# A change to a kernel

A Trainium2 kernel in Tile. Each change is traced through the code before it is run; then its result is given, and at the end why.

## The inputs

From the reference program:

~~~python
D_MODEL = 1024
BATCH = 1
SEQ = 512
DEPTH = 2
GRID_W = 64
CTX_LEN = 256
MIX_WIDTH = D_MODEL
RET_WIDTH = MIX_WIDTH // 2
POOL_WIDTH = MIX_WIDTH - RET_WIDTH
RET_HEADS = 4
RET_HEAD_DIM = RET_WIDTH // RET_HEADS
RET_CHUNK = 128
POOL_WINDOWS = (2, 4, 8, 16)
POOL_GROUPS = len(POOL_WINDOWS)
POOL_GROUP_DIM = POOL_WIDTH // POOL_GROUPS
IN_PROJ_WIDTH = 4 * RET_WIDTH + POOL_WIDTH
IN_PROJ_SPLITS = (RET_WIDTH, 2 * RET_WIDTH, 3 * RET_WIDTH, 4 * RET_WIDTH)
N_GROUPS = 4
EXPERTS_PER_GROUP = 8
N_EXPERTS = N_GROUPS * EXPERTS_PER_GROUP
TOP_K = 2
EXPERT_FF = D_MODEL // 2
MOE_BLOCK = 128
ROPE_BASE = 10000.0
NORM_EPS = 1e-6
kernel_name = "hybrid_retention_pool_hmoe_dit"
_drawn_inputs = setup_inputs
def setup_inputs(seed: int = 0) -> dict:
    key = jax.random.key(seed)
    ks = jax.random.split(key, 24)
    f32 = jnp.float32
    def nrm(k, shape, scale):
        return jax.random.normal(k, shape, f32) * scale
    gamma0 = 1.0 - 2.0 ** (-5.0 - np.arange(RET_HEADS, dtype=np.float32))
    logit0 = jnp.asarray(np.log(gamma0 / (1.0 - gamma0)), f32)
    return {
        "x": nrm(ks[0], (BATCH, SEQ, D_MODEL), 1.0),
        "c": nrm(ks[1], (BATCH, D_MODEL), 1.0),
        "ctx": nrm(ks[2], (BATCH, CTX_LEN, D_MODEL), 1.0),
        "c_ctx": nrm(ks[3], (D_MODEL,), 1.0),
        "ada_w": nrm(ks[4], (DEPTH, D_MODEL, 6 * D_MODEL), 0.5 * D_MODEL ** -0.5),
        "ada_b": nrm(ks[5], (DEPTH, 6 * D_MODEL), 0.02),
        "norm1_g": 1.0 + nrm(ks[6], (DEPTH, D_MODEL), 0.1),
        "w_in": nrm(ks[7], (DEPTH, D_MODEL, IN_PROJ_WIDTH), D_MODEL ** -0.5),
        "decay_fwd": logit0[None, :] + nrm(ks[8], (DEPTH, RET_HEADS), 0.05),
        "decay_bwd": logit0[None, :] + nrm(ks[9], (DEPTH, RET_HEADS), 0.05),
        "pool_w": nrm(ks[10], (DEPTH, POOL_GROUPS, POOL_GROUP_DIM, POOL_GROUP_DIM), POOL_GROUP_DIM ** -0.5),
        "pool_scale": 1.0 + nrm(ks[11], (DEPTH, POOL_WIDTH), 0.1),
        "w_out": nrm(ks[12], (DEPTH, MIX_WIDTH, D_MODEL), MIX_WIDTH ** -0.5),
        "norm2_g": 1.0 + nrm(ks[13], (DEPTH, D_MODEL), 0.1),
        "router_g_w": nrm(ks[14], (DEPTH, D_MODEL, N_GROUPS), D_MODEL ** -0.5),
        "router_g_b": nrm(ks[15], (DEPTH, N_GROUPS), 0.01),
        "router_e_w": nrm(ks[16], (DEPTH, D_MODEL, N_EXPERTS), D_MODEL ** -0.5),
        "router_e_b": nrm(ks[17], (DEPTH, N_EXPERTS), 0.01),
        "exp_w_gate": nrm(ks[18], (DEPTH, N_EXPERTS, D_MODEL, EXPERT_FF), D_MODEL ** -0.5),
        "exp_w_up": nrm(ks[19], (DEPTH, N_EXPERTS, D_MODEL, EXPERT_FF), D_MODEL ** -0.5),
        "exp_w_down": nrm(ks[20], (DEPTH, N_EXPERTS, EXPERT_FF, D_MODEL), EXPERT_FF ** -0.5),
        "final_norm_g": 1.0 + nrm(ks[21], (D_MODEL,), 0.1),
    }
def setup_inputs(seed=0):
    import zlib
    import numpy as np
    out = dict(_drawn_inputs(seed))
    spreads = {}
    factors = {'router_g_b': 32.017, 'router_e_b': 6.64}
    for name, (base, spread) in spreads.items():
        noise = np.random.default_rng([zlib.crc32(name.encode()), seed]).standard_normal(out[name].shape)
        drawn = base * np.exp(spread * noise) if base else spread * noise
        out[name] = __import__('jax').numpy.asarray(drawn.astype(out[name].dtype))
    for name, factor in factors.items():
        out[name] = (out[name] * factor).astype(out[name].dtype)
    return out
~~~

## The kernel

This version passes the check below. Parts that the changes do not touch are left out, as marked.

~~~python
import math
from contextlib import ExitStack
import concourse.bass as bass
import concourse.tile as tile
from concourse import mybir
from concourse._compat import with_exitstack
F32 = mybir.dt.float32
F16 = mybir.dt.float16
BF16 = mybir.dt.bfloat16
I32 = mybir.dt.int32
U32 = mybir.dt.uint32
AF = mybir.ActivationFunctionType
ALU = mybir.AluOpType
AX = mybir.AxisListType
ET = mybir.EngineType
D = 1024
NLAT = 512
NCTX = 256
DEPTH = 2
H = 4
KC = 8
NE = 32
FF = 512
CAP = 96
WS = 64.0
IWS = 1.0 / WS
VS = 1024.0
EPS = 1e-6
KSC = 128.0 ** -0.5
WINS = (2, 4, 8, 16)
# ... lines 31 to 36 stand in the diff
@with_exitstack
def kernel_body(ctx: ExitStack, tc: tile.TileContext, a: dict, out: bass.AP):
    nc = tc.nc
    pc = ctx.enter_context(tc.tile_pool(name="const", bufs=1))
    pg = ctx.enter_context(tc.tile_pool(name="g", bufs=NG))
    prw = ctx.enter_context(tc.tile_pool(name="r", bufs=NR))
    pw = ctx.enter_context(tc.tile_pool(name="w", bufs=10))
    ps_ = ctx.enter_context(tc.tile_pool(name="s", bufs=6))
    pp = ctx.enter_context(tc.tile_pool(name="p", bufs=8, space=bass.MemoryType.PSUM))
    pd = ctx.enter_context(tc.tile_pool(name="d", bufs=1, space=bass.MemoryType.DRAM))
    ctx.enter_context(tc.manual_schedule())
    def G(shape, dt, name):
        return pg.tile(shape, dt, name=name, tag="G")
    def R(shape, dt, name):
        return prw.tile(shape, dt, name=name, tag="R")
    def W(shape, dt, name="wt"):
        return pw.tile(shape, dt, name=name, tag="W")
    def S(shape, dt=F32, name="st"):
        return ps_.tile(shape, dt, name=name, tag="S")
    def P(shape, name="pt"):
        return pp.tile(shape, F32, name=name, tag="P")
    V, A, Q, T = nc.vector, nc.scalar, nc.gpsimd, nc.tensor
    modr = [pd.tile([4, 2, D], F32, name=f"modr{l}") for l in range(DEPTH)]
    xs = [pd.tile([6 * 128, D], F32, name=f"xs{l}") for l in range(DEPTH)]
    items = []
    def ada_item(l, s, c):
        if s == 0:
            return ("ada", l, s, c), a["ada0"][l, c], [128, 4, 512]
        return ("ada", l, s, c), a["ada_w"][l, :, 2048:4096].rearrange("(p c) f -> p c f", c=KC)[:, c, :], [128, 2048]
    def mod_item(l, sec, q):
        return ("mod", l, sec, q), a["ada_w"][l, :, sec * D:(sec + 1) * D].rearrange(
            "(p c) f -> p c f", c=KC)[:, 2 * q:2 * q + 2, :], [128, 2, D]
    def win_item(l, g, hf):
        return ("win", l, g, hf), a["w_in"][l, g, hf * 512:(hf + 1) * 512, :].rearrange(
            "(c p) f -> p c f", p=128), [128, 4, 512]
    def wout_item(l, n, hf):
        return ("wout", l, n, hf), a["w_out"][l, hf * 512:(hf + 1) * 512, n * 512:(n + 1) * 512].rearrange(
            "(c p) f -> p c f", p=128), [128, 4, 512]
    def exp_item(l, e, m, hf):
        if m < 2:
            src = a[("exp_w_gate", "exp_w_up")[m]][l, e, hf * 512:(hf + 1) * 512, :].rearrange(
                "(c p) f -> p c f", p=128)
            return ("exp", l, e, m, hf), src, [128, 4, 512]
        src = a["exp_w_down"][l, e, hf * 256:(hf + 1) * 256, :].rearrange("(c p) f -> p c f", p=128)
        return ("exp", l, e, m, hf), src, [128, 2, 1024]
    MATS = [4, 0, 1, 2, 3]
    pk = [ada_item(0, 1, c) for c in range(KC)] + [ada_item(1, 0, c) for c in range(KC)]
    mk = [mod_item(0, s, q) for s in (4, 5) for q in range(4)]
    ada_plan = [[[] for _ in range(20)]]
    for n in ADA_PE:
        ada_plan[0][n].append(pk.pop(0))
    for n in ADA_DVE:
        ada_plan[0][n].append(mk.pop(0))
    assert not pk and not mk
    mk = [(1, s, q) for s in range(2, 6) for q in range(4)]
    ada_plan.append([[mod_item(*mk[n - 4])] if n > 3 else [] for n in range(20)])
    for l in range(DEPTH):
        if l:
            items += [win_item(l, g, hf) for g in (4, 0) for hf in range(2)]
        else:
            for n in (0, 1, "w0", 2, 3, "w1", 4, 5, 6, 7):
                items.append(win_item(0, 4, int(n[1])) if isinstance(n, str) else ada_item(0, 0, n))
        for n in range(20):
            mi, sub = divmod(n, 4)
            if sub < 2 and l <= mi < 4:
                items.append(win_item(l, MATS[mi + 1], sub))
            if mi == 4 and sub >= 2:
                items.append(wout_item(l, 0, sub - 2))
            items += ada_plan[l][n]
        items += [wout_item(l, 1, 0), wout_item(l, 1, 1)]
        ex = [exp_item(l, e, m, hf) for e in range(NE) for m in range(3) for hf in range(2)]
        items += ex[:2]
        items += ex[2:]
    st = {"nl": 0, "ng": 0, "depth": 4}
    raws = {}
    def pump():
        while st["nl"] < len(items) and st["nl"] - st["ng"] < st["depth"]:
            key, src, shape = items[st["nl"]]
            t = R(shape, F32, "raw")
            nc.sync.dma_start(out=t, in_=src)
            raws[key] = t
            st["nl"] += 1
    def get(*key):
        assert items[st["ng"]][0] == key, (items[st["ng"]][0], key)
        if key not in raws:
            st["depth"] = max(st["depth"], 1)
            pump()
        t = raws.pop(key)
        st["ng"] += 1
        return t
    cf = pc.tile([128, a["cf"].shape[1]], F32, name="cf")
    cvt = pc.tile([128, 80], F32, name="cv")
# ... lines 129 to 131 left out
    sel = pc.tile([128, KC, 32], F32, name="sel")
# ... lines 133 to 138 left out
    for j in range(2):
        t = G([128, 2, D], F32, "x")
        nc.sync.dma_start(out=t, in_=x_src[j * 256:(j + 1) * 256, :].rearrange("(t p) d -> p t d", p=128))
        xt.append(t)
    nc.sync.dma_start(out=cf[:, 0:CF0], in_=a["cf"][:, 0:CF0])
    st["depth"] = 5
# ... lines 145 to 154 left out
    iot32 = cslice(32)
# ... lines 156 to 164 left out
    par = pc.tile([128, a["par"].shape[1]], F32, name="par")
# ... lines 166 to 170 left out
    ones_c = pc.tile([128, 1], F32, name="ones_c")
    V.memset(ones_c, 1.0 / 128.0)
    mhalf = pc.tile([128, 8], F32, name="mhalf")
    V.memset(mhalf, -0.5)
    ones32 = pc.tile([128, 32], F32, name="ones32")
    V.memset(ones32, 1.0)
    ones16 = pc.tile([128, 128], F16, name="ones16")
    V.memset(ones16, 1.0)
    tri16 = pc.tile([128, 128], F16, name="tri16")
    zero16 = pc.tile([1, 4 * CAP], F16, name="zero16")
    V.memset(zero16, 0.0)
    dpos = pc.tile([128, 128], F32, name="dpos")
    dneg = pc.tile([128, 128], F32, name="dneg")
    lg = pc.tile([128, 16], F32, name="lg")
    nlg = pc.tile([128, 16], F32, name="nlg")
    lg128 = pc.tile([128, 16], F32, name="lg128")
    cdec = pc.tile([128, 16], F32, name="cdec")
    kdec = pc.tile([128, 16], F32, name="kdec")
    def decay_tables():
        lgx = pc.tile([128, 4, 16], F32, name="lgx")
        u, z, z2, acc = (lgx[:, i, :] for i in range(4))
        V.tensor_scalar(u, dec, -1.0, None, op0=ALU.mult)
        V.tensor_tensor(u, u, dec, op=ALU.max)
        A.activation(u, u, AF.Exp, scale=-1.0)
        V.tensor_scalar(z, u, 2.0, None, op0=ALU.add)
        V.reciprocal(z, z)
        V.tensor_tensor(z, z, u, op=ALU.mult)
        V.tensor_tensor(z2, z, z, op=ALU.mult)
# ... lines 199 to 204 left out
        V.tensor_tensor(acc, acc, z, op=ALU.mult)
        V.tensor_scalar(lg, dec, 0.0, None, op0=ALU.min)
        V.scalar_tensor_tensor(lg, acc, -2.0, lg, op0=ALU.mult, op1=ALU.add)
        V.tensor_scalar(nlg, lg, -1.0, None, op0=ALU.mult)
        V.tensor_scalar(lg128, lg, 128.0, None, op0=ALU.mult)
# ... lines 210 to 213 left out
    abT = [pc.tile([128, 16, 2], F32, name=f"abT{l}") for l in range(DEPTH)]
    adaps = {}
    ada_late = []
    def ada_chunk(l, s, c):
        first, last = (c % 2 == 0, c % 2 == 1) if s == 0 else (c == 0, c == KC - 1)
        if first:
            adaps[l, s] = P([128, 512], "adap")
        pt = adaps[l, s]
        raw = get("ada", l, s, c)
        for j in range(4):
            if s == 0:
                lhs, rhs = sel[:, 4 * (c % 2) + j, :], raw[:, j, :]
            else:
                lhs, rhs = sel[:, c, :], raw[:, j * 512:(j + 1) * 512]
# ... lines 228 to 232 left out
        bt = W([128, 512], F32, "adab")
        if s == 0:
            V.tensor_copy(bt, pt)
            ada_late.append((l, c // 2, bt))
            return
        nc.sync.dma_start(out=bt, in_=a["adab1"])
        V.tensor_tensor(bt, pt, bt, op=ALU.add)
# ... lines 240 to 244 left out
    def mod_chunk(l, sec, q):
        nv = 2 if l == 0 or sec < 2 else 1
        raw = get("mod", l, sec, q)
        if q == 0:
            accs[l, sec] = R([128, nv, D], F32, "acc")
        if q == 2 and sec >= 2:
            bt = W([128, 512], F32, "adab")
            nc.sync.dma_start(out=bt[0:64 * nv], in_=a["adab"][l, sec - 2, 0:64 * nv])
            gt = None
            if sec == 4:
                gt = W([128, 512], F32, "adag")
                nc.sync.dma_start(out=gt[0:64 * nv], in_=a["gm"][l, 0:64 * nv])
            adabg[l, sec] = (bt, gt)
        acc = accs[l, sec]
        for i in range(2):
            for v in range(nv):
                w_ = sel[:, 2 * q + i, v:v + 1]
                if q == 0 and i == 0:
                    V.tensor_scalar(acc[:, v], raw[:, i], w_, None, op0=ALU.mult)
                else:
                    V.scalar_tensor_tensor(acc[:, v], raw[:, i], w_, acc[:, v], op0=ALU.mult, op1=ALU.add)
        pump()
        if q == 3:
            mod_done.append((l, sec, nv))
    mod_done = []
    def mod_sums(keep=0):
        while len(mod_done) > keep:
            l, sec, nv = mod_done.pop(0)
            acc = accs.pop((l, sec))
            if sec < 2:
                pt = P([128, KC, 2], "abp")
# ... lines 276 to 280 left out
                V.tensor_tensor(o, pt, adac[:, l, sec].unsqueeze(2).to_broadcast([128, KC, 2]), op=ALU.add)
                if sec:
                    V.scalar_tensor_tensor(o, o, 1.0, adac[:, l, 2].unsqueeze(2).to_broadcast([128, KC, 2]),
                                           op0=ALU.add, op1=ALU.mult)
                continue
            np_ = 64 * nv
            bt, gt = adabg.pop((l, sec))
            pt = P([128, 512], "adap")
            for j in range(2 * nv):
# ... lines 290 to 296 left out
            for j in range(2 * nv):
                nc.sync.dma_start(out=modr[l][sec - 2, j // 2, (j % 2) * 512:(j % 2 + 1) * 512].unsqueeze(0),
                                  in_=bt[32 * j:32 * j + 1, :])
    def ada_columns():
        while ada_late:
            l, q, bt = ada_late.pop(0)
            tp = P([128, 2, 2, 2], "abp")
# ... lines 304 to 307 left out
            for sec in range(2):
                V.tensor_tensor(o[:, sec], tp[:, sec], ad[:, sec, q].unsqueeze(2).to_broadcast([128, 2, 2]), op=ALU.add)
            V.scalar_tensor_tensor(o[:, 1], o[:, 1], 1.0, ad[:, 2, q].unsqueeze(2).to_broadcast([128, 2, 2]),
                                   op0=ALU.add, op1=ALU.mult)
    def mod_rows(l, sec, nv=2, tmp_=True):
        t = (R if tmp_ else G)([128, nv, D], F32, "modrow")
        nc.scalar.dma_start(out=t, in_=modr[l][sec, 0:nv].unsqueeze(0).to_broadcast([128, nv, D]))
        return t
    rwa = pc.tile([128, 2, KC, 36], F32, name="rwa")
    rba = pc.tile([128, 2, 36], F32, name="rba")
    def rms(xin, eng=None):
        sq = W([128, D], BF16, "sqj")
        ss = S([128, 1], F32, "ss")
        A.activation(sq, xin, AF.Square, accum_out=ss)
        (eng or V).tensor_scalar(ss, ss, 1.0 / D, EPS, op0=ALU.mult, op1=ALU.add)
        Q.tensor_tensor(ss, ss, mhalf[:, 0:1], op=ALU.pow)
        return ss
    def conv_half(t, hi, lo):
        A.activation(hi, t, AF.Copy, scale=WS)
        V.scalar_tensor_tensor(lo, t, WS, hi, op0=ALU.mult, op1=ALU.subtract)
    convs = {}
    def conv_w(kind, l, g, hf):
        if hf == 0:
            convs[kind, l, g] = (G([128, KC, 512], F16, "whi"), G([128, KC, 512], F16, "wlo"))
        hi, lo = convs[kind, l, g]
        t = get(kind, l, g, hf)
        conv_half(t, hi[:, 4 * hf:4 * hf + 4, :], lo[:, 4 * hf:4 * hf + 4, :])
# ... lines 335 to 339 left out
    def split(hi, lo, src, eng=None):
        A.activation(hi, src, AF.Copy)
        (eng or V).tensor_tensor(lo, src, hi, op=ALU.subtract)
    SEGS = ((0, 0, 4), (1, 4, 2))
    def x_transpose(xtiles, v, chunks, dst):
        nt = SEGS[v][2]
        pts = [P([128, 512], "xT") for _ in chunks]
# ... lines 347 to 352 left out
    def alloc_hT():
        return (G([128, KC, 512], F16, "hTh"), G([128, KC, 512], F16, "hTl"), G([128, 2, KC, 256], F16, "hTc"))
    mod_pend = []
    def mod_flush(keep=0):
        while len(mod_pend) > keep:
            lo, tmp, hi, eng = mod_pend.pop(0)
            eng.tensor_tensor(lo, tmp, hi, op=ALU.subtract)
    def modulate(l, hT, src, v, c, in_sbuf):
# ... lines 361 to 364 left out
        hi = hTh[:, c, :] if v == 0 else hTc[:, 0, c, :]
        lo = hTl[:, c, :] if v == 0 else hTc[:, 1, c, :]
# ... lines 367 to 370 left out
        else:
            tmp = W([128, 512], F32, "hmod")[:, :n]
            V.tensor_scalar(tmp, src, sc, sh, op0=ALU.mult, op1=ALU.add)
            A.activation(hi, src, AF.Identity, scale=sc, bias=sh)
        mod_pend.append((lo, tmp, hi, Q if c % 2 else V))
        mod_flush(2)
    def x_transpose_mod(l, xtiles, hT, v, chunks=range(KC)):
        nt = SEGS[v][2]
        gs_ = 4 if v == 0 else 2
        for c0 in chunks[::gs_]:
            pts = [P([128, 512], "xT") for _ in range(gs_)]
# ... lines 382 to 396 left out
        (eng or V).tensor_scalar(late[0], late[0], late[1], None, op0=ALU.mult)
    def proj_T(hT, wt, col, do_ctx=True, do_lat=True):
        hTh, hTl, hTc = hT
        hi, lo = wt
        sl = slice(col * 128, (col + 1) * 128)
        pl = pcx = None
        if do_lat:
            pl = P([128, 512], "pjl")
            for c in range(KC):
                mm3(pl, hi[:, c, sl], lo[:, c, sl], hTh[:, c, :], hTl[:, c, :], c == 0, c == KC - 1)
        if do_ctx:
            pcx = P([128, 512], "pjc")[:, 0:256]
            for c in range(KC):
                mm3(pcx, hi[:, c, sl], lo[:, c, sl], hTc[:, 0, c, :], hTc[:, 1, c, :], c == 0, c == KC - 1)
        return pl, pcx
    def pool_lat(hT, wt, pls, chunks, groups=range(4)):
        hi, lo = wt
        for c in chunks:
            for g in groups:
                sl = slice(g * 128, (g + 1) * 128)
                mm3(pls[g], hi[:, c, sl], lo[:, c, sl], hT[0][:, c, :], hT[1][:, c, :], c == 0, c == KC - 1)
    def proj_v(hT, wt, vt):
        hTh, hTl, hTc = hT
        hi, lo = wt
        sl = slice(256, 384)
        for t0, nt in ((0, 4), (4, 2)):
# ... lines 423 to 457 left out
        V.tensor_tensor(dm, dm, ident, op=ALU.add)
# ... lines 459 to 463 left out
        for t0, nt in ((0, 4), (4, 2)):
# ... lines 465 to 476 left out
        for dst, k_, t in ((pA[:, 0], f, 4), (pA[:, 1], b, 5), (pA[:, 2], f, 5), (pA[:, 3], b, 4),
                           (pB[:, 0], f, 0), (pC[:, 0], b, 3), (pB[:, 1], f, 1), (pC[:, 1], b, 2),
                           (pB[:, 2], f, 2), (pC[:, 2], b, 1)):
            T.matmul(dst, lhsT=k_[:, t, :], rhs=vt[:, t, :], start=True, stop=True)
        V.tensor_copy(sg_[:, 0:2], pA[:, 0:2])
        add = [(pA[:, 2], pA[:, 3])] + [(pB[:, i], pC[:, i]) for i in range(3)]
        for k_, (af, ab) in enumerate(add):
# ... lines 484 to 491 left out
        for t0, nt in job["segs"]:
# ... lines 493 to 499 left out
        for d, t0, nt in ((0, 0, 4), (1, 0, 4), (0, 5, 1), (1, 4, 1)):
# ... lines 501 to 508 left out
        for (t0, nt), sw in zip(job["segs"], job["sw"]):
# ... lines 510 to 528 left out
    def ret_mean(job):
        job["rs"] = []
        pm = P([128, 512], "pm")
        for (t0, nt), sq in zip(job["segs"], job["sq"]):
# ... lines 533 to 535 left out
        nt = sum(n for _, n in job["segs"])
# ... lines 537 to 540 left out
    def ret_out(job):
        rs = job["rs"]
        for (t0, nt), og in zip(job["segs"], job["og"]):
# ... lines 544 to 548 left out
            hi, lo = mix_dst(job["mix"], job["h"], t0 * 128, n)
            split(hi, lo, og[:, :n], Q)
    def pool_front(l, g, pl, pcx):
        w = WINS[g]
        nt = 808 if pcx is not None else 528
        pb = G([128, 2, 808], F32, "pb")
# ... lines 555 to 563 left out
        for o, n, src, _ in streams:
# ... lines 565 to 568 left out
        k_ = 2
# ... lines 570 to 575 left out
        for o, n, _, t0 in streams:
# ... lines 577 to 584 left out
    def pool_mm(pf, mix, pwt):
        l, g, cur, streams = pf
        for o, n, _, t0 in streams:
# ... lines 588 to 591 left out
            hi, lo = mix_dst(mix, 4 + g, t0, n)
# ... lines 593 to 669 left out
    def out_and_route(l, mix, job, nt):
        mh, ml, mc = mix
        nv = 2 if nt > 4 else 1
        wts = [convs.pop(("wout", l, 0))]
        rt = Route(l, nt)
        h2 = []
# ... lines 676 to 680 left out
        def y_mm(i, n, chunks, last):
            hi, lo = wts[n]
# ... lines 683 to 706 left out
        def norm2(i, last):
# ... lines 708 to 713 left out
            for n in range(2):
                sl = slice(n * 512, (n + 1) * 512)
                hf_ = W([128, 512], F32, "h2f")
                if last and n == 0:
                    A.activation(hf_, xx[:, sl], AF.Copy, scale=ss)
                    lows.append(conv_hi(l, 0, 2, 0))
# ... lines 720 to 724 left out
                hi, lo = ht[:, 0, i % 2, sl], ht[:, 1, i % 2, sl]
                A.activation(hi, hf_, AF.Copy)
                if last and n:
                    return lambda: V.tensor_tensor(lo, hf_, hi, op=ALU.subtract)
                Q.tensor_tensor(lo, hf_, hi, op=ALU.subtract)
# ... lines 730 to 733 left out
        def rt_tr(i, qs):
            for q in qs:
                pt = P([128, 4, 128], "h2p")
# ... lines 737 to 739 left out
                hb = W([128, 512], F32, "h2T")
                A.copy(hb, pt.rearrange("p m n -> p (m n)"))
                hb_t[i, q] = hb
        def rt_mm(i, wait=False):
            v = 0 if i < 4 else 1
            pr = P([128, 512], "prl")
# ... lines 746 to 752 left out
        def rt_logits(i):
            V.scalar_tensor_tensor(rt.L[:, i, 0:36], prs.pop(i)[:, 0:36], ssx[i], rba[:, 0 if i < 4 else 1, :],
# ... lines 755 to 757 left out
        def router_load():
            t = W([128, 128], F32, "rcol")
            for s_ in range(2):
                for v in range(nv):
                    o = (s_ * nv + v) * KC
                    nc.scalar.dma_start(out=t[o:o + KC, :], in_=modr[l][1 + s_, v].rearrange("(c p) -> c p", p=128))
            rcol.append(t)
        def router_cols():
            n = 2 * nv * KC
            pt = P([128, 512], "rcp")
            T.transpose(pt[:, 0:n], rcol[0][0:n, :], ident[0:n, 0:n])
            ab = W([128, 2, nv, KC], F32, "rab")
            V.tensor_copy(ab.rearrange("p s v c -> p (s v c)"), pt[:, 0:n])
            rcol[0] = ab
        def router_prep():
            ab = rcol[0]
            pb = P([128, 512], "rcb")
            for v in range(nv):
                V.tensor_tensor(rwa[:, v], rw[:, l], ab[:, 1, v].unsqueeze(2).to_broadcast([128, KC, 36]), op=ALU.mult)
                for c in range(KC):
                    T.matmul(pb[:, v * 36:(v + 1) * 36], lhsT=ab[:, 0, v, c:c + 1].to_broadcast([128, 128]),
                             rhs=rw[:, l, c, :], start=(c == 0), stop=(c == KC - 1))
                V.tensor_tensor(rba[:, v], pb[:, v * 36:(v + 1) * 36], rb[:, l, :], op=ALU.add)
        def load_rows(v):
            if v == 0:
                rows.append(R([128, nv, D], F32, "modrow"))
                nc.scalar.dma_start(out=rows[0], in_=modr[l][0, 0:nv].unsqueeze(0).to_broadcast([128, nv, D]))
            t = R([128, 2, D], F32, "modrow")
            (nc.sync if v else nc.scalar).dma_start(out=t, in_=modr[l][1:3, v].unsqueeze(0).to_broadcast([128, 2, D]))
            rows.append(t)
# ... lines 788 to 803 left out
        wts.append(convs.pop(("wout", l, 1)))
        ret_out(job)
        y_mm(0, 1, heads + pools, False)
        st["depth"] = NR - 2
        conv_e(l, 0, 0, 0)
        router_prep()
        for i in range(nt):
# ... lines 811 to 827 left out
            elif i:
                rt_mm(i - 1, lastt)
                if not lastt:
                    rt.choose(i - 1)
# ... lines 832 to 837 left out
            if i == 1:
                rt_mm(0)
                rt.choose(0)
            resid(i, 1, V)
            if lastt:
                rt_tr(i, (1,))
                rt_logits(i - 1)
                rt.choose(i - 1)
# ... lines 846 to 853 left out
        st["depth"] = NR
# ... lines 855 to 858 left out
        rt.positions(0, i)
        rt_logits(i)
        pe = W([128, nt, CAP], F16, "pe")
        rt.choose(i, [lambda j=j: make_sel(pe, rt.posm[:, :, 0:1], (j,), V) for j in range(i)])
        g0 = gather_first(h2, pe, nt, range(2))
        new_conv(l, 0, 2)
        low = norm2(i, True)
        rt.positions(i, nt)
        make_sel(pe, rt.posm[:, :, 0:1], (i,), V)
        low()
        g0 += gather_first(h2, pe, nt, range(2, 4))
        conv_lo(lows.pop())
        conv_lo(conv_hi(l, 0, 2, 1))
        return h2, rt, (pe, g0)
    class Route:
        def __init__(self, l, nt):
            self.nt = nt
            self.tmp = G([128, nt, 232], F32, "rtmp")
            self.L = self.tmp[:, :, 0:40]
            V.memset(self.L[:, :, 36:40], -1e30)
            self.ix = W([128, nt, 16], U32, "rix")
            self.oh = W([128, nt, 32], F16, "roh")
            self.v4 = pc.tile([128, nt, 32, 4], F16, name=f"rv{l}", tag="rv")
            self.posm = pc.tile([128, nt, 32], F32, name=f"rp{l}", tag="rp")
            self.ov = pc.tile([128, 6, 32], F32, name=f"ov{l}", tag="ov")
            self.novi = pc.tile([1, 1], I32, name=f"nov{l}")
        def choose(self, i, between=()):
# ... lines 886 to 906 left out
            V.tensor_scalar(o1, iot32, ef[:, 0:1], None, op0=ALU.is_equal)
            V.scalar_tensor_tensor(self.oh[:, i], iot32, ef[:, 1:2], o1, op0=ALU.is_equal, op1=ALU.add)
        def positions(self, i0, i1):
            nt, oh = i1 - i0, self.oh
            pos = P([128, 512], "pos")[:, 0:nt * 32].rearrange("p (t e) -> p t e", e=32)
# ... lines 912 to 915 left out
            V.scalar_tensor_tensor(self.posm[:, i0:i1], pos, 1.0, oh[:, i0:i1], op0=ALU.add, op1=ALU.mult)
        def values(self):
            nt, tmp, oh, v4 = self.nt, self.tmp, self.oh, self.v4
            g0, o1, o2, tv = tmp[:, :, 56:60], tmp[:, :, 120:152], tmp[:, :, 152:184], tmp[:, :, 184:216]
            gs, w1, w2, ex = (tmp[:, :, 220 + i] for i in range(4))
            def bc(x, n=32):
                return x.unsqueeze(2).to_broadcast([128, nt, n])
            V.tensor_tensor(g0, self.L[:, :, 32:36], bc(tmp[:, :, 40], 4), op=ALU.subtract)
            V.tensor_tensor(ex, tmp[:, :, 49], tmp[:, :, 48], op=ALU.subtract)
            A.activation(g0, g0, AF.Exp)
            A.activation(ex, ex, AF.Exp)
            V.tensor_tensor(o2, oh, o1, op=ALU.subtract)
            V.tensor_tensor(v4[:, :, :, 0], oh, bc(tokv[:, 0:nt]), op=ALU.mult)
            V.tensor_reduce(gs, g0, axis=AX.X, op=ALU.add)
            V.tensor_scalar(w1, ex, 1.0, None, op0=ALU.add)
            V.reciprocal(gs, gs)
            V.reciprocal(w1, w1)
            V.tensor_tensor(w1, w1, gs, op=ALU.mult)
            V.tensor_tensor(w2, w1, ex, op=ALU.mult)
            V.tensor_tensor(o1, o1, bc(w1), op=ALU.mult)
            V.tensor_tensor(o2, o2, bc(w2), op=ALU.mult)
            V.tensor_tensor(tv, o1, o2, op=ALU.add)
            V.tensor_scalar(tv, tv, VS, None, op0=ALU.mult)
            for q in range(1, 4):
                V.tensor_copy(v4[:, :, :, q], tv)
                if q < 3:
                    V.tensor_tensor(tv, tv, v4[:, :, :, q], op=ALU.subtract)
        def overflow(self):
            nt = self.nt
            cnt = P([128, 512], "cnt")[:, 0:32]
            for j in range(nt):
                T.matmul(cnt, lhsT=ones16, rhs=self.oh[:, j, :], start=(j == 0), stop=(j == nt - 1))
            ov = self.ov
            nb, cu, cv_ = ov[:, 0], ov[:, 1], ov[:, 2]
            V.tensor_copy(cv_, cnt)
            V.tensor_scalar(nb, cv_, float(CAP), None, op0=ALU.is_gt)
            m = 2
            while m * CAP < nt * 128:
                V.scalar_tensor_tensor(nb, cv_, float(m * CAP), nb, op0=ALU.is_gt, op1=ALU.add)
                m += 1
            src, dst = nb, cu
            for k_ in (1, 2, 4, 8, 16):
                V.tensor_copy(dst[:, 0:k_], src[:, 0:k_])
                V.tensor_tensor(dst[:, k_:], src[:, k_:], src[:, 0:32 - k_], op=ALU.add)
                src, dst = dst, (cv_ if dst is cu else cu)
            self.nb, self.cum = nb, src
            V.tensor_copy(self.novi, src[0:1, 31:32])
    def make_sel(dst, posb, tiles, eng=None):
        for i in tiles:
            (eng or Q).tensor_scalar(dst[:, i, :], iot1, posb[:, i, :], None, op0=ALU.is_equal)
    def gather_mm(h2, pe, nt, tiles, pts):
        for k, pt in pts:
            q, r = divmod(k, 2)
            for m in range(4):
                c = 4 * q + m
                for i in tiles:
                    T.matmul(pt[:, m, :], lhsT=h2[i // 2][:, r, i % 2, c * 128:(c + 1) * 128],
                             rhs=pe[:, i, :], start=False, stop=(i == nt - 1 and m == 3))
    def gather_first(h2, pe, nt, ks):
        pts = [(k, P([128, 4, CAP], "pgx")) for k in ks]
        for _, pt in pts:
            T.matmul(pt.rearrange("p m n -> p (m n)"), lhsT=zero16[0:1, 0:128], rhs=zero16[0:1, 0:4 * CAP],
                     start=True, stop=False)
        gather_mm(h2, pe, nt, range(nt - 1), pts)
        return pts
    def gather_last(h2, pe, nt, pts):
        gather_mm(h2, pe, nt, (nt - 1,), pts)
        xh = W([128, KC, CAP], F16, "xh")
        xl = W([128, KC, CAP], F16, "xl")
# ... lines 985 to 987 left out
    def gather(h2, pe, nt):
        xh = W([128, KC, CAP], F16, "xh")
        xl = W([128, KC, CAP], F16, "xl")
        for q in range(2):
            for r, dst in ((0, xh), (1, xl)):
                pt = P([128, 4, CAP], "pgx")
                for m in range(4):
                    c = 4 * q + m
                    for i in range(nt):
                        T.matmul(pt[:, m, :], lhsT=h2[i // 2][:, r, i % 2, c * 128:(c + 1) * 128],
                                 rhs=pe[:, i, :], start=(i == 0), stop=(i == nt - 1))
                if r == 0:
                    A.copy(dst[:, 4 * q:4 * q + 4, :], pt)
                else:
                    V.tensor_copy(dst[:, 4 * q:4 * q + 4, :], pt)
        return xh, xl
    def slot_vals(pe, v4e, nt):
        pv = P([128, 512], "psv")
        for i in range(nt):
            T.matmul(pv[0:CAP, 0:4], lhsT=pe[:, i, :], rhs=v4e(i), start=(i == 0), stop=(i == nt - 1))
        sv = S([128, 8], F32, "sv")
        si = S([128, 1], I32, "si")
        V.tensor_copy(sv[0:CAP, 0:1], pv[0:CAP, 0:1])
        V.tensor_reduce(sv[0:CAP, 1:2], pv[0:CAP, 1:4], axis=AX.X, op=ALU.add)
        V.tensor_scalar(sv[0:CAP, 1:2], sv[0:CAP, 1:2], IWS / VS, None, op0=ALU.mult)
        V.tensor_scalar(sv[0:CAP, 2:3], sv[0:CAP, 0:1], 0.5, 8192.0, op0=ALU.is_lt, op1=ALU.mult)
        V.scalar_tensor_tensor(si[0:CAP], sv[0:CAP, 0:1], -1.0, sv[0:CAP, 2:3], op0=ALU.add, op1=ALU.add)
        if nt > 4:
            V.tensor_scalar(sv[0:CAP, 4:5], sv[0:CAP, 0:1], NLAT + 0.5, None, op0=ALU.is_lt)
            V.tensor_scalar(sv[0:CAP, 5:6], sv[0:CAP, 0:1], NLAT + 0.5, None, op0=ALU.is_gt)
        return sv, si
    def gate_up(w, xe, out_ps):
        hi, lo = w
        xh, xl = xe
        for f in range(4):
            sl = slice(f * 128, (f + 1) * 128)
            for c in range(KC):
                mm3(out_ps[:, f, :], hi[:, c, sl], lo[:, c, sl], xh[:, c, :], xl[:, c, :], c == 0, c == KC - 1)
    def act_gate(pg_):
        sg = W([128, 4, CAP], F32, "sg")
        A.activation(sg, pg_, AF.Silu, scale=IWS)
        return sg
    def act_up(pu, sg):
        V.scalar_tensor_tensor(sg, pu, IWS, sg, op0=ALU.mult, op1=ALU.mult)
        at = W([128, 2, 4, CAP], F16, "at")
        A.copy(at[:, 0], sg)
        V.tensor_tensor(at[:, 1], sg, at[:, 0], op=ALU.subtract)
        return at
    def down(w, at, sv, yt):
        hi, lo = w
        for n in range(2):
            pt = P([128, 512], "pdn")
            for f in range(4):
                mm3(pt[0:CAP, :], at[:, 0, f, :], at[:, 1, f, :], hi[:, f, n * 512:(n + 1) * 512],
                    lo[:, f, n * 512:(n + 1) * 512], f == 0, f == 3)
            A.activation(yt[0:CAP, n * 512:(n + 1) * 512], pt[0:CAP, :], AF.Copy, scale=sv[0:CAP, 1:2])
    def gate_rows(yg, sv, g2r, nv):
        if nv == 1:
            return [g2r[0:CAP, 0, n * 512:(n + 1) * 512] for n in range(2)]
        gs = []
        for n in range(2):
            sl = slice(n * 512, (n + 1) * 512)
            gn = yg[0:CAP, 1, sl]
            gc = W([128, 512], F32, "gc")[0:CAP, :]
            Q.tensor_tensor(gn, g2r[0:CAP, 0, sl], sv[0:CAP, 4:5].to_broadcast([CAP, 512]), op=ALU.mult)
            Q.tensor_tensor(gc, g2r[0:CAP, 1, sl], sv[0:CAP, 5:6].to_broadcast([CAP, 512]), op=ALU.mult)
            Q.tensor_tensor(gn, gn, gc, op=ALU.add)
            gs.append(gn)
        return gs
    def scatter(l, yg, si, gs, eng):
        yt = yg[:, 0, :]
        for n in range(2):
            yn = yt[0:CAP, n * 512:(n + 1) * 512]
            eng.tensor_tensor(yn, yn, gs[n], op=ALU.mult)
        Q.indirect_dma_start(
            out=xs[l], out_offset=bass.IndirectOffsetOnAxis(ap=si[0:CAP, :1], axis=0),
            in_=yt[0:CAP, :], in_offset=None, bounds_check=6 * 128 - 1, oob_is_err=False,
            compute_op=ALU.add)
    def new_conv(l, e, m):
        shp = [128, KC, 512] if m < 2 else [128, 4, 1024]
        convs[l, e, m] = (G(shp, F16, "whi"), G(shp, F16, "wlo"))
    def conv_e(l, e, m, hf):
        if hf == 0:
            new_conv(l, e, m)
        hi, lo = convs[l, e, m]
        t = get("exp", l, e, m, hf)
        k_ = 4 if m < 2 else 2
        conv_half(t, hi[:, k_ * hf:k_ * hf + k_, :], lo[:, k_ * hf:k_ * hf + k_, :])
        pump()
    def conv_hi(l, e, m, hf):
        k_ = 4 if m < 2 else 2
        sl = slice(k_ * hf, k_ * hf + k_)
        hi, lo = convs[l, e, m]
        t = get("exp", l, e, m, hf)
        A.activation(hi[:, sl, :], t, AF.Copy, scale=WS)
        return lo[:, sl, :], t, hi[:, sl, :]
    def conv_lo(low):
        lo, t, hi = low
        V.scalar_tensor_tensor(lo, t, WS, hi, op0=ALU.mult, op1=ALU.subtract)
        pump()
    def moe(l, h2, rt, pe0, nt, post_load=None):
        nv = 2 if nt > 4 else 1
        posm, v4 = rt.posm, rt.v4
        pes = {}
        def prep(e):
            pe = W([128, nt, CAP], F16, "pe")
            make_sel(pe, posm[:, :, e:e + 1], range(nt))
            pes[e] = pe
        def front_x(e):
            return gather(h2, pes[e], nt)
# ... lines 1098 to 1103 stand in the diff
        rt.values()
        g2r = mod_rows(l, 3, nv, False)
        sv = None
# ... lines 1107 to 1115 stand in the diff
                gs = gate_rows(yg, sv, g2r, nv)
            pgt = P([128, 4, CAP], "pgate")
            gate_up(convs.pop((l, e, 0)), xe, pgt)
            sg = act_gate(pgt)
            if nx:
                conv_e(l, e + 1, 0, 0)
                if not early:
                    conv_e(l, e + 1, 0, 1)
            put = P([128, 4, CAP], "pup")
            gate_up(convs.pop((l, e, 1)), xe, put)
            at = act_up(put, sg)
            if sv is None:
                sv, si = front_v(e)
                rt.overflow()
# ... lines 1130 to 1136 stand in the diff
            elif l == 0:
                st["depth"] = 4
                conv_w("win", 1, 4, 0)
                conv_w("win", 1, 4, 1)
            else:
# ... lines 1142 to 1211 stand in the diff
    dtabs = decay_tables()
    next(dtabs)
    norm_in_place(xt)
    V.tensor_scalar(iot1, iot[:, 0:CAP], 1.0, None, op0=ALU.add)
    V.tensor_scalar(tri16, dtab, 0.0, None, op0=ALU.is_gt)
    V.tensor_scalar(dpos, dtab, 0.0, None, op0=ALU.max)
    V.tensor_scalar(dneg, dtab, -1.0, 0.0, op0=ALU.mult, op1=ALU.max)
    xT = [G([128, 4, 512], F32, "xTl") for _ in range(2)]
    x_transpose(xt, 0, range(4), xT)
    hT = alloc_hT()
    def quarter(q):
        for c in (2 * q, 2 * q + 1):
            ada_chunk(0, 0, c)
    def columns(q):
        ada_columns()
        for c in (2 * q, 2 * q + 1):
            modulate(0, hT, xT[c // 4][:, c % 4, :], 0, c, True)
    next(dtabs, None)
    quarter(0)
    wt = convs["win", 0, 4] = (G([128, KC, 512], F16, "whi"), G([128, KC, 512], F16, "wlo"))
    raw = get("win", 0, 4, 0)
    A.activation(wt[0][:, 0:2, :], raw[:, 0:2, :], AF.Copy, scale=WS)
    columns(0)
    V.scalar_tensor_tensor(wt[1][:, 0:2, :], raw[:, 0:2, :], WS, wt[0][:, 0:2, :], op0=ALU.mult, op1=ALU.subtract)
    mod_flush()
    conv_half(raw[:, 2:4, :], wt[0][:, 2:4, :], wt[1][:, 2:4, :])
    pump()
    pls = [P([128, 512], "pjl") for _ in range(4)]
    xc = G([128, 2, D], F32, "x")
    nc.sync.dma_start(out=xc, in_=c_src.rearrange("(t p) d -> p t d", p=128))
    xTc = G([128, KC, 256], F32, "xTc")
    for q in range(1, 4):
        pool_lat(hT, wt, pls, (2 * q - 2,))
        if q < 3:
            x_transpose(xt, 0, (2 * q + 2, 2 * q + 3), xT)
        else:
            x_transpose([xc], 1, range(2), [xTc])
            x_transpose([xc], 1, range(2, 4), [xTc])
        quarter(q)
        if q == 3:
            x_transpose([xc], 1, range(4, 6), [xTc])
        if q == 2:
            st["depth"] = 5
        pool_lat(hT, wt, pls, (2 * q - 1,), (0, 1))
        columns(q)
        mod_flush()
# ... lines 1258 to 1271 left out
    st["depth"] = 4
    mix, job = mixer(0, hT, True, pls)
    h2, rt, pe0 = out_and_route(0, mix, job, 6)
    moe(0, h2, rt, pe0, 6)
    xt = []
    for j in range(3):
        t = G([128, 2, D], F32, "x")
# ... lines 1279 to 1281 left out
        xt.append(t)
# ... lines 1283 to 1286 left out
    pls = [P([128, 512], "pjl") for _ in range(4)]
    for hf in range(2):
        conv_w("win", 1, 0, hf)
# ... lines 1290 to 1293 left out
    st["depth"] = 4
    mix, job = mixer(1, hT, False, pls)
    h2, rt, pe0 = out_and_route(1, mix, job, 4)
    fg = []
    def load_fg():
        fg.append(G([128, D], F32, "fg"))
        nc.scalar.dma_start(out=fg[0], in_=a["fng"].unsqueeze(0).to_broadcast([128, D]))
    moe(1, h2, rt, pe0, 4, load_fg)
    xf = []
    for i in range(4):
        xx = G([128, D], F32, "xf")
        (nc.scalar if i % 2 else nc.sync).dma_start(out=xx, in_=xs[1][i * 128:(i + 1) * 128, :])
        xf.append(xx)
    for i, xx in enumerate(xf):
        ss = rms(xx)
        V.scalar_tensor_tensor(xx, xx, ss, fg[0], op0=ALU.mult, op1=ALU.mult)
        nc.sync.dma_start(out=out[0, i * 128:(i + 1) * 128, :], in_=xx)
def _constants(np):
# ... lines 1312 to 1331 left out
    iot32 = np.broadcast_to(np.arange(32, dtype=f)[None], (128, 32))
    iotg = np.floor(iot32 / 8).astype(f)
# ... lines 1334 to 1338 left out
    pcol = np.stack([127 - p, p], axis=1).astype(f)
    dt = (np.arange(128)[None, :] - p[:, None]).astype(f)
    return np.concatenate([ident, edge, iot, iot32, iotg, tokv, colsel, pcol, dt, cos, sin], axis=1).astype(f)
def _arrays(inputs):
# ... lines 1343 to 1345 left out
    o = {n: g[n] for n in ("x", "ctx", "ada_w", "pool_w", "w_out", "exp_w_gate", "exp_w_up", "exp_w_down")}
# ... lines 1347 to 1349 left out
    adac = np.concatenate([b0, gn], axis=1).transpose(3, 0, 1, 2).reshape(128, 48)
    cs = np.stack([g["c"].reshape(128, KC), g["c_ctx"].reshape(128, KC)], axis=2).reshape(128, 16)
    dec = np.stack([g["decay_fwd"], g["decay_bwd"]], axis=1).reshape(1, 16)
    o["cvec"] = np.ascontiguousarray(np.concatenate([cs, adac, np.broadcast_to(dec, (128, 16))], axis=1))
    w = g["w_in"].reshape(DEPTH, D, 5, 4, 128)
    heads = w[:, :, 0:4].transpose(0, 3, 1, 2, 4).reshape(DEPTH, 4, D, 512)
    pool = w[:, :, 4].reshape(DEPTH, 1, D, 512)
    o["w_in"] = np.ascontiguousarray(np.concatenate([heads, pool], axis=1))
# ... lines 1358 to 1365 left out
    rw = np.concatenate([g["router_e_w"], g["router_g_w"]], axis=2)
    rw = rw.reshape(DEPTH, KC, 128, 36).transpose(2, 0, 1, 3).reshape(128, -1)
    rb = np.concatenate([g["router_e_b"], g["router_g_b"]], axis=1).reshape(1, 72)
    psc = g["pool_scale"].reshape(DEPTH, 4, 128).transpose(2, 0, 1).reshape(128, 8)
    o["par"] = np.ascontiguousarray(np.concatenate(
        [rw, np.broadcast_to(rb, (128, 72)), psc], axis=1))
    o["fng"] = g["final_norm_g"]
    return o
def kernel(**inputs):
# ... lines 1375 to 1382 left out
    o = nc.dram_tensor("out_0_dram", (1, NLAT, D), F32, kind="ExternalOutput").ap()
# ... lines 1384 to 1387 left out
~~~

## The check

Each version is built for the chip and then run in the instruction-level simulator with its race detector on. The run must end, and the outputs must be finite and agree with the reference within bounds. A version can fail by a data race, a semaphore race, a deadlock, NaN or inf, wrong values, a read of memory that it has not written, or a refusal by the build. The simulator fills memory that was never written with NaN and refuses most reads of bytes that still belong to an earlier tile. Tile gives a tile its slot at its first write; tiles of one tag take their slots in the order in which the code first writes them, while other ready work may be reordered; a deadlock over slots is found when the kernel is built.

## Change 1, to the kernel above

~~~diff
--- before.py
+++ after.py
@@ -31,6 +31,7 @@
 NG = 14
 NR = 7
 EARLY_UP = (28, 30)
+OVF = 8
 CF0 = 522
 ADA_PE = [0, 1, 2, 3, 4, 4, 6, 6, 8, 8, 10, 12, 12, 14, 16, 18]
 ADA_DVE = [5, 7, 9, 11, 13, 15, 17, 18]
@@ -1098,6 +1099,67 @@
         def front_v(e):
             pe = pes.pop(e)
             return slot_vals(pe, lambda i: v4[:, i, e, :], nt)
+        def overflow_blocks():
+            _, vals = nc.values_load_multi_w_load_instructions(
+                rt.novi[0:1, 0:1], engines=mybir.ALL_ENGINES, min_val=0, max_val=16)
+            nov = vals[0]
+            bc = pc.tile([128, 6], F32, name=f"bc{l}")
+            eix = pc.tile([1, 1], I32, name=f"eix{l}")
+            V.memset(bc[:, 0:1], -1.0)
+            with tc.If(nov > 0):
+                with tc.For_i(0, nov) as _i:
+                    V.tensor_scalar(bc[:, 0:1], bc[:, 0:1], 1.0, None, op0=ALU.add)
+                    cmp, eq = rt.ov[:, 3], rt.ov[:, 4]
+                    V.tensor_scalar(cmp, rt.cum, bc[:, 0:1], None, op0=ALU.is_le)
+                    V.tensor_reduce(bc[:, 1:2], cmp, axis=AX.X, op=ALU.add)
+                    V.tensor_tensor(cmp, cmp, rt.nb, op=ALU.mult)
+                    V.tensor_reduce(bc[:, 2:3], cmp, axis=AX.X, op=ALU.add)
+                    V.tensor_tensor(bc[:, 3:4], bc[:, 0:1], bc[:, 2:3], op=ALU.subtract)
+                    V.tensor_scalar(bc[:, 3:4], bc[:, 3:4], 1.0, float(CAP), op0=ALU.add, op1=ALU.mult)
+                    V.tensor_scalar(eq, iot32, bc[:, 1:2], None, op0=ALU.is_equal)
+                    V.tensor_copy(eix, bc[0:1, 1:2])
+                    _, ev = nc.values_load_multi_w_load_instructions(
+                        eix[0:1, 0:1], engines=[ET.SP], min_val=0, max_val=NE - 1)
+                    ev = ev[0]
+                    eqb = eq.unsqueeze(1).to_broadcast([128, nt, 32])
+                    pm = W([128, nt, 32], F32, "pm2")
+                    V.tensor_tensor(pm, posm, eqb, op=ALU.mult)
+                    pb = W([128, nt, 1], F32, "pb2")
+                    V.tensor_reduce(pb[:, :, 0], pm, axis=AX.X, op=ALU.add)
+                    V.tensor_scalar(pb[:, :, 0], pb[:, :, 0], bc[:, 3:4], None, op0=ALU.subtract)
+                    vb = W([128, nt, 4], F16, "vb2")
+                    for q in range(4):
+                        V.tensor_tensor(pm, v4[:, :, :, q], eqb, op=ALU.mult)
+                        vf = W([128, nt], F32, "vf2")
+                        V.tensor_reduce(vf, pm, axis=AX.X, op=ALU.add)
+                        V.tensor_copy(vb[:, :, q], vf)
+                    pe = W([128, nt, CAP], F16, "pe")
+                    make_sel(pe, pb, range(nt))
+                    xe = gather(h2, pe, nt)
+                    sv, si = slot_vals(pe, lambda i: vb[:, i, :], nt)
+                    rawb = R([128, 2048], F32, "raw")
+                    def weights(m):
+                        shp = [128, KC, 512] if m < 2 else [128, 4, 1024]
+                        hi, lo = G(shp, F16, "whi"), G(shp, F16, "wlo")
+                        nm = ("exp_w_gate", "exp_w_up", "exp_w_down")[m]
+                        rr, k_ = (512, 4) if m < 2 else (256, 2)
+                        for hf in range(2):
+                            raw = rawb.rearrange("p (c n) -> p c n", c=k_)
+                            nc.sync.dma_start(out=raw, in_=a[nm][l, bass.ds(ev, 1), hf * rr:(hf + 1) * rr, :].rearrange(
+                                "a (c p) f -> p (a c) f", p=128))
+                            conv_half(raw, hi[:, k_ * hf:k_ * hf + k_, :], lo[:, k_ * hf:k_ * hf + k_, :])
+                        return hi, lo
+                    pgt = P([128, 4, CAP], "pgate")
+                    gate_up(weights(0), xe, pgt)
+                    sg = act_gate(pgt)
+                    put = P([128, 4, CAP], "pup")
+                    gate_up(weights(1), xe, put)
+                    at = act_up(put, sg)
+                    wd = weights(2)
+                    yg = G([128, 2, D], F32, "ye")
+                    gs = gate_rows(yg, sv, g2r, nv)
+                    down(wd, at, sv, yg[:, 0, :])
+                    scatter(l, yg, si, gs, V)
         st["depth"] = NR
         pes[0], g0 = pe0
         xe = gather_last(h2, pes[0], nt, g0)
@@ -1107,9 +1169,7 @@
         for e in range(NE):
             nx = e + 1 < NE
             early = e >= EARLY_UP[l]
-            if e == NE - 2:
-                st["depth"] = NR - 1
-            if nx:
+            if nx and e != OVF:
                 prep(e + 1)
             yg = G([128, 2, D], F32, "ye")
             if sv is not None:
@@ -1130,7 +1190,8 @@
                 gs = gate_rows(yg, sv, g2r, nv)
             if nx:
                 conv_e(l, e + 1, *((0, 1) if early else (1, 0)))
-                xe = front_x(e + 1)
+                if e != OVF:
+                    xe = front_x(e + 1)
                 if early:
                     conv_e(l, e + 1, 1, 0)
                 conv_e(l, e + 1, 1, 1)
@@ -1142,70 +1203,17 @@
                 post_load()
             down(convs.pop((l, e, 2)), at, sv, yg[:, 0, :])
             scatter(l, yg, si, gs, Q if nx else V)
+            if e == OVF - 2:
+                st["depth"] = NR - 1
+            if e == OVF:
+                overflow_blocks()
+                st["depth"] = NR
+                prep(e + 1)
+                xe = front_x(e + 1)
             if nx:
                 sv, si = front_v(e + 1)
                 conv_e(l, e + 1, 2, 0)
                 conv_e(l, e + 1, 2, 1)
-        _, vals = nc.values_load_multi_w_load_instructions(
-            rt.novi[0:1, 0:1], engines=mybir.ALL_ENGINES, min_val=0, max_val=16)
-        nov = vals[0]
-        bc = pc.tile([128, 6], F32, name=f"bc{l}")
-        eix = pc.tile([1, 1], I32, name=f"eix{l}")
-        V.memset(bc[:, 0:1], -1.0)
-        with tc.If(nov > 0):
-            with tc.For_i(0, nov) as _i:
-                V.tensor_scalar(bc[:, 0:1], bc[:, 0:1], 1.0, None, op0=ALU.add)
-                cmp, eq = rt.ov[:, 3], rt.ov[:, 4]
-                V.tensor_scalar(cmp, rt.cum, bc[:, 0:1], None, op0=ALU.is_le)
-                V.tensor_reduce(bc[:, 1:2], cmp, axis=AX.X, op=ALU.add)
-                V.tensor_tensor(cmp, cmp, rt.nb, op=ALU.mult)
-                V.tensor_reduce(bc[:, 2:3], cmp, axis=AX.X, op=ALU.add)
-                V.tensor_tensor(bc[:, 3:4], bc[:, 0:1], bc[:, 2:3], op=ALU.subtract)
-                V.tensor_scalar(bc[:, 3:4], bc[:, 3:4], 1.0, float(CAP), op0=ALU.add, op1=ALU.mult)
-                V.tensor_scalar(eq, iot32, bc[:, 1:2], None, op0=ALU.is_equal)
-                V.tensor_copy(eix, bc[0:1, 1:2])
-                _, ev = nc.values_load_multi_w_load_instructions(
-                    eix[0:1, 0:1], engines=[ET.SP], min_val=0, max_val=NE - 1)
-                ev = ev[0]
-                eqb = eq.unsqueeze(1).to_broadcast([128, nt, 32])
-                pm = W([128, nt, 32], F32, "pm2")
-                V.tensor_tensor(pm, posm, eqb, op=ALU.mult)
-                pb = W([128, nt, 1], F32, "pb2")
-                V.tensor_reduce(pb[:, :, 0], pm, axis=AX.X, op=ALU.add)
-                V.tensor_scalar(pb[:, :, 0], pb[:, :, 0], bc[:, 3:4], None, op0=ALU.subtract)
-                vb = W([128, nt, 4], F16, "vb2")
-                for q in range(4):
-                    V.tensor_tensor(pm, v4[:, :, :, q], eqb, op=ALU.mult)
-                    vf = W([128, nt], F32, "vf2")
-                    V.tensor_reduce(vf, pm, axis=AX.X, op=ALU.add)
-                    V.tensor_copy(vb[:, :, q], vf)
-                pe = W([128, nt, CAP], F16, "pe")
-                make_sel(pe, pb, range(nt))
-                xe = gather(h2, pe, nt)
-                sv, si = slot_vals(pe, lambda i: vb[:, i, :], nt)
-                ws = []
-                rawb = R([128, 2048], F32, "raw")
-                for m in range(3):
-                    shp = [128, KC, 512] if m < 2 else [128, 4, 1024]
-                    hi, lo = G(shp, F16, "whi"), G(shp, F16, "wlo")
-                    nm = ("exp_w_gate", "exp_w_up", "exp_w_down")[m]
-                    rr, k_ = (512, 4) if m < 2 else (256, 2)
-                    for hf in range(2):
-                        raw = rawb.rearrange("p (c n) -> p c n", c=k_)
-                        nc.sync.dma_start(out=raw, in_=a[nm][l, bass.ds(ev, 1), hf * rr:(hf + 1) * rr, :].rearrange(
-                            "a (c p) f -> p (a c) f", p=128))
-                        conv_half(raw, hi[:, k_ * hf:k_ * hf + k_, :], lo[:, k_ * hf:k_ * hf + k_, :])
-                    ws.append((hi, lo))
-                pgt = P([128, 4, CAP], "pgate")
-                gate_up(ws[0], xe, pgt)
-                sg = act_gate(pgt)
-                put = P([128, 4, CAP], "pup")
-                gate_up(ws[1], xe, put)
-                at = act_up(put, sg)
-                yg = G([128, 2, D], F32, "ye")
-                gs = gate_rows(yg, sv, g2r, nv)
-                down(ws[2], at, sv, yg[:, 0, :])
-                scatter(l, yg, si, gs, V)
     iot1 = pc.tile([128, CAP], F16, name="iot1")
     st["depth"] = NR
     pump()
~~~

### Trace

1. Hunks in order.
 - The constants gain `OVF = 8`.
 - `moe` gains a nested function `overflow_blocks()`. It holds the old tail block: `bc`, `eix`, `rt.ov[:, 3:5]`, tags W, P, S, G and R, and the scatter into `xs[l]`. Its weight conversion is now a helper `weights(m)`, called just before each use instead of three times in advance.
 - The depth drop at `e == NE - 2` goes. `prep(e + 1)` is skipped at e = 8.
 - `xe = front_x(e + 1)` is skipped at e = 8.
 - After the scatter, depth becomes `NR - 1` at e = 6. At e = 8 the overflow runs, depth returns to 7, then `prep(9)` and `front_x(9)` run. The tail block is removed.

2. Names and scope. Does the nested function overwrite loop state? It assigns `sv, si, xe, pe, gs, at, yg, pgt, put` as its own locals, so the outer `sv, si, xe` survive. It reads `g2r`, `posm`, `v4`, `h2`, `nt`, `l` by closure. `g2r = mod_rows(...)` is assigned after the `def` but before the loop, hence before the call at e = 8. `weights` reads `ev` and `rawb`, both bound before its first call. Every name resolves.

3. Who writes the moved reads first? `rt.novi`, `rt.cum` and `rt.nb` come from `rt.overflow()`, called in the `if sv is None` branch. Because `sv` starts as None, that is trip e = 0, eight trips early. `v4` is filled by `rt.values()` before the loop, and `posm` by `positions` in `out_and_route`. `cmp` and `eq` use `ov` rows 3 and 4, while `overflow` leaves its results in rows 0 to 2. `bc[:, 0:1]` has its memset to -1 before the loop, and columns 1, 2 and 3 are written on each trip before their reads. All bytes have a writer.

4. Expert 9's path. Trip 7: `prep(8)`, then `front_x(8)`, then `front_v(8)` pops `pes[8]`. Trip 8: no `prep(9)`, no `front_x(9)`; `conv_e(8+1, 1, 0)` and `conv_e(9, 1, 1)` still run. After the scatter: overflow, `prep(9)` sets `pes[9]`, `front_x(9)` reads it, and `front_v(9)` pops it. Trip 9: `prep(10)`, and `gate_up` takes the `xe` of 9. Trip 31 has `nx` False. Each `pes[e]` is made once and popped once.

5. R slots: can `rawb` find a seventh? Depth is 7 until the end of trip 6, so seven raws may be outstanding. Depth then becomes 6. The next `conv_e(7, 2, 0)` gets one (7 to 6), and its `pump()` finds 6 < 6 false and loads nothing. Later gets each take one and load one. At overflow at most 6 unread raws hold slots, and the last consumed raw is released by `conv_half` of expert 9's up weights, ahead in program order. 6 + 1 = 7 = NR. The six held raws need no consumer inside the loop, so `rawb` waits on nothing behind it. It closes.

6. The removed drop at `NE - 2`: does the end of layer 0 now need more than seven R slots? Only `rawb` could have needed that reserve, and it no longer lives there. At the end of trip 30 up to seven raws of layer 1 may be loaded. Trip 31 sets depth to 4 and two `conv_w("win", 1, 4, ...)` leave five. The two `conv_w("win", 1, 0, hf)` then take that to three, plus refills up to four. The item order is unchanged, so `get`'s assertion still matches. Some lines between moe and the mixer are left out; the printed ones show no R demand that five held slots would block.

7. G slots at overflow, layer 0 (NG = 14). Held across it: `h2`, three pairs for nt = 6; `g2r`, one; experts 9's gate and up hi/lo, four. That is 8. `rtmp` has its last read in `values`, expert 8's matrices have been consumed by `down`, and its `ye` is released by the scatter. Six remain. Inside: `weights(0)` takes 2, `weights(1)` 2, `weights(2)` 2, making 14. `ye` is the fifteenth. Is that a deadlock? The gate matmuls, emitted before `weights(1)` is even built, are the last readers of `weights(0)`, so its two slots come free on work that precedes `ye`'s first write. The same holds for the up pair. With the old order of three conversions up front it would have been tight as well; the helper emits each consumer before the next pair. Layer 1 has two `h2` tiles, so one slot more. No cycle appears.

8. W (10), S (6), P (8). At overflow expert 8's `xe`, `sg`, `at` are spent, and `pes[9]` with its two gathered tiles does not yet exist, which is what the skipped calls secure. Inside, `pm`, `pb`, `vb`, a `vf`, `pe`, `xh`, `xl` make seven live at most, then `sg`, `gc`, `at` come after `pm` and `pb` are dead. S holds two. P holds gather, slot-value, gate, up and down banks, with no accumulation group open outside.

9. State across the runtime loop. Prefetched raw DMAs and converted expert 9 weights cross the `If` and `For_i`. Are their waits lost with the semaphore reset at the back edge? Semaphores are generated by the framework, which tracks every tile access. Layer 0's old tail likewise left layer 1's win matrices and raws pending over this loop, so the same sort of crossing is carried by the same tracking. The back edge drains and takes all-engine barriers.

10. Adds into `xs[l]`. The Trainium skill's DMA page warns that an accumulating DMA loses an update if another access to the same bytes lands between its read and write, and that only the semaphore wait protects it. Here e = 8's scatter, each block's scatter and e = 9's scatter all name the tile `xs[l]`, so the tracked dependence orders them. Sums are commutative apart from rounding. Unused slots get index 8191 or more, dropped by `bounds_check`.

11. Values inside the block. Block numbers, `ev`, `pm`, `pb`, `vb` are computed as before. `rawb` is rewritten per half: the DMA's write after `conv_half`'s two reads is tracked on one tile. `weights(2)` after `act_up` only moves work. For layer 1, nv = 1, so `gate_rows` slices `g2r` and `ye` is first written by `down`. Operand engines are unchanged: Q touches SBUF only, and PSUM is read by V and A.

12. Weighing: no certain fault was found. The riskiest new access is the first write of `ye` inside the loop with 14 G slots taken, closed by `gate_up(weights(0), xe, pgt)` standing before `weights(1)`; next is `rawb`, closed by `if e == OVF - 2: st["depth"] = NR - 1`. The residual risk is a slot deadlock through some tile held in unprinted lines. The forecast is that it passes.

Verdict before the run: it passes the check (chance of passing: 84 in 100).

### Result

The version deadlocked.

~~~text
DeadlockException: Deadlock detected!
Tile whi_7362 (needed by I-7177, BassTileConditionalBlock from kernel.py::1109) is waiting for a slot of tag 'G' of pool 'g' (bufs=14); only 8 of that tag's slots are held (by h2_0_2934, h2_1_3136, h2_2_3346, modrow_3648, whi_7006, whi_7117, wlo_7007, wlo_7118), but this control-flow block can't start until as many are free as its body uses.
If the tiles on a line above must be live at the same time, raise bufs= for their tag or give some of them another tag.
  line 1392, in kernel: with tile.TileContext(nc) as tc:
~~~

## Trying a fix

The message says the control-flow block cannot start: 8 of tag G's 14 slots are held, leaving 6. The holders are three `h2` tiles, `g2r` (`modrow_3648`) and two `whi`/`wlo` pairs, expert 9's gate and up. The body names seven G tiles, three pairs from `hi, lo = G(shp, F16, "whi"), G(shp, F16, "wlo")` plus `ye`. Step 7 lets the body reuse slots as it runs, but the block cannot start until enough are free, and the refusal shows that it wants more than 6. Moving the call to `if e == OVF:` set this off, because expert 9's pairs are read only after the block. The body must want at most 6. One `hi`, `lo` pair rewritten for each matrix gives 3 and leaves the early conversions of expert 9 in place.

~~~diff
--- before.py
+++ after.py
@@ -1139,7 +1139,7 @@
                     sv, si = slot_vals(pe, lambda i: vb[:, i, :], nt)
                     rawb = R([128, 2048], F32, "raw")
+                    whb, wlb = G([128, 4096], F16, "whi"), G([128, 4096], F16, "wlo")
                     def weights(m):
-                        shp = [128, KC, 512] if m < 2 else [128, 4, 1024]
-                        hi, lo = G(shp, F16, "whi"), G(shp, F16, "wlo")
+                        hi, lo = (t.rearrange("p (c n) -> p c n", c=KC if m < 2 else 4) for t in (whb, wlb))
                         nm = ("exp_w_gate", "exp_w_up", "exp_w_down")[m]
                         rr, k_ = (512, 4) if m < 2 else (256, 2)
~~~

The body now names three G tiles, `whb`, `wlb` and `ye`, against 6 free slots in layer 0 and 7 in layer 1. Each rewrite of the pair follows the matmuls that read it in program order, and the tracked tile orders them, so no cycle arises. Both shapes hold 4096 elements per partition, so the views fit. What remains is another tag's free slots at entry, above all W's, or a fault in crossing the loop with prefetched tiles that the build error hid. Chance of passing: 83 in 100.

The patched version passed the check.

The run confirms that the body's three G tiles fit the six free slots in layer 0, and that no second fault shows in the check; the patched version was not run on a chip. For the check, the patch cures the fault and keeps the move to `if e == OVF:`. Inside the block, with or without the patch, converting one matrix cannot run beside the matmuls of the previous one.

## Why change 1 failed

The deciding rule comes from the message: where its body uses no more tiles of a tag than the tag has `bufs`, a control-flow block, here the one under `with tc.If(nov > 0):`, starts only when that tag has as many free slots as its body makes tiles. Tiles that are read after the block cannot free theirs while it waits.

The old tail named the same seven G tiles, but ran after the last expert. In layer 0 it found six slots held, by `h2`, `g2r` and the one `conv_w("win", 1, 4, ...)` pair, and eight free.

On a chip. The build stops while the instructions are being ordered, so no program exists and nothing reaches a chip.

The trace in hindsight. Step 7 went wrong. It counted eight held and seven wanted correctly, then closed with "its two slots come free on work that precedes `ye`'s first write". That assumes the block may start with six slots and recycle inside, whereas the message refuses the start itself. The step's remark that the old order "would have been tight as well" holds at the new place, though not at the old tail; the helper's order does not help, since the body makes seven G tiles in either order. Step 12 rested its forecast on the same recycling when it called `ye`'s slot closed by `gate_up(weights(0), xe, pgt)`.

Step 9 looked at semaphores and the back edge of the `If` and `For_i`, and not at what entering them requires.

Step 8 counted the W tiles live at once, not the tiles made. The layer 0 body makes 14 W tiles against bufs=10, and 9 P tiles against 8, yet the patched version has these and passes. So the entry count cannot be an uncapped sum of tiles; its exact form is not shown. For G, program-order reuse would have needed fewer than six, so such reuse was not credited.

To carry over. When a runtime `If` or loop moves to a place where more tiles stay live, compare the free slots of each tag at its entry with the tiles its body makes. Where the body makes more tiles than the tag has `bufs`, as here for W and P, that count alone does not mean a refusal. Do not count on slots recycled inside the body to let it start.
